# A change to a kernel

A Trainium2 kernel in Tile. Each change is traced through the code before it is run; then its result is given, and at the end why.

## The inputs

From the reference program:

~~~python
D_MODEL = 1024
BATCH = 1
SEQ = 512
DEPTH = 1
DEC_BATCH = 1
DEC_SEQ = 2048
PAST_LEN = 128
HEAD_DIM = 64
DIFF_HEADS = D_MODEL // (4 * HEAD_DIM)
DIFF_VDIM = 2 * HEAD_DIM
DIFF_WIDTH = DIFF_HEADS * DIFF_VDIM
SWA_HEADS = D_MODEL // (2 * HEAD_DIM)
SWA_KV_HEADS = SWA_HEADS // 4
SWA_GROUP = SWA_HEADS // SWA_KV_HEADS
SWA_WIDTH = SWA_HEADS * HEAD_DIM
MIX_WIDTH = DIFF_WIDTH + SWA_WIDTH
WINDOW = 128
BLOCK = 128
QBLOCK = 128
N_EXPERTS = 16
EXPERT_FF = 1024
CAPACITY_FACTOR = 2
ROPE_THETA = 10000.0
EPS = 1e-6
W_DQ = DIFF_HEADS * 2 * HEAD_DIM
W_DK = DIFF_HEADS * 2 * HEAD_DIM
W_DV = DIFF_WIDTH
W_SQ = SWA_HEADS * HEAD_DIM
W_SK = SWA_KV_HEADS * HEAD_DIM
W_SV = SWA_KV_HEADS * HEAD_DIM
IN_WIDTH = W_DQ + W_DK + W_DV + W_SQ + W_SK + W_SV
kernel_name = "hymba_diff_band_gqa_expert_choice_encoder"
_drawn_inputs = setup_inputs
def setup_inputs(seed: int = 0) -> dict:
    key = jax.random.key(seed)
    ks = jax.random.split(key, 24)
    f32 = jnp.float32
    nrm = lambda k, shape, s: jax.random.normal(k, shape, f32) * s
    gain = lambda k, shape: 1.0 + 0.05 * jax.random.normal(k, shape, f32)
    return {
        "x_prompt": nrm(ks[0], (BATCH, SEQ, D_MODEL), 1.0),
        "x_sample": nrm(ks[1], (DEC_BATCH, DEC_SEQ, D_MODEL), 1.0),
        "attn_norm": gain(ks[2], (DEPTH, D_MODEL)),
        "w_in": nrm(ks[3], (DEPTH, D_MODEL, IN_WIDTH), D_MODEL ** -0.5),
        "diff_q_norm": gain(ks[4], (DEPTH, HEAD_DIM)),
        "diff_k_norm": gain(ks[5], (DEPTH, HEAD_DIM)),
        "lambda_q1": nrm(ks[6], (DEPTH, HEAD_DIM), 0.1),
        "lambda_k1": nrm(ks[7], (DEPTH, HEAD_DIM), 0.1),
        "lambda_q2": nrm(ks[8], (DEPTH, HEAD_DIM), 0.1),
        "lambda_k2": nrm(ks[9], (DEPTH, HEAD_DIM), 0.1),
        "diff_subln": gain(ks[10], (DEPTH, DIFF_VDIM)),
        "swa_q_norm": gain(ks[11], (DEPTH, HEAD_DIM)),
        "swa_k_norm": gain(ks[12], (DEPTH, HEAD_DIM)),
        "swa_sink": nrm(ks[13], (DEPTH, SWA_HEADS), 0.5),
        "w_out": nrm(ks[14], (DEPTH, MIX_WIDTH, D_MODEL), MIX_WIDTH ** -0.5),
        "ffn_norm": gain(ks[15], (DEPTH, D_MODEL)),
        "w_router": nrm(ks[16], (DEPTH, D_MODEL, N_EXPERTS), D_MODEL ** -0.5),
        "w_gate": nrm(ks[17], (DEPTH, N_EXPERTS, D_MODEL, EXPERT_FF), D_MODEL ** -0.5),
        "w_up": nrm(ks[18], (DEPTH, N_EXPERTS, D_MODEL, EXPERT_FF), D_MODEL ** -0.5),
        "w_down": nrm(ks[19], (DEPTH, N_EXPERTS, EXPERT_FF, D_MODEL), EXPERT_FF ** -0.5),
    }
def setup_inputs(seed=0):
    import zlib
    import numpy as np
    out = dict(_drawn_inputs(seed))
    spreads = {}
    factors = {'lambda_q1': 87.24,
     'lambda_k2': 100.924,
     'swa_q_norm': 6.672,
     'swa_k_norm': 8.0,
     'swa_sink': 8.0,
     'lambda_k1': 3.313}
    for name, (base, spread) in spreads.items():
        noise = np.random.default_rng([zlib.crc32(name.encode()), seed]).standard_normal(out[name].shape)
        drawn = base * np.exp(spread * noise) if base else spread * noise
        out[name] = __import__('jax').numpy.asarray(drawn.astype(out[name].dtype))
    for name, factor in factors.items():
        out[name] = (out[name] * factor).astype(out[name].dtype)
    return out
~~~

## The kernel

This version passes the check below. Parts that the changes do not touch are left out, as marked.

~~~python
import math
from contextlib import ExitStack
import concourse.bass as bass
import concourse.tile as tile
from concourse import mybir
from concourse.masks import make_identity
F32 = mybir.dt.float32
F32R = mybir.dt.float32r
BF = mybir.dt.bfloat16
I32 = mybir.dt.int32
AF = mybir.ActivationFunctionType
OP = mybir.AluOpType
AX = mybir.AxisListType.X
PSUM = bass.MemoryType.PSUM
DRAM = bass.MemoryType.DRAM
P = 128
D = 1024
KD = D // P
HD = 64
NS, NP = 16, 4
# ... lines 21 to 23 left out
E = 16
CS, CP = 256, 64
# ... lines 26 to 62 left out
        after = [[] for _ in range(n)]
# ... lines 64 to 92 left out
def hybrid_encoder_kernel(tc, a, out_s, out_p):
    nc = tc.nc
    ctx = ExitStack()
    def pool(stack, name, bufs=1, space=None, side=None):
# ... lines 97 to 102 left out
    with ctx:
# ... lines 104 to 117 left out
        ident = cst.tile([P, P], F32, name="ident")
        ones = cst.tile([P, P], BF, name="ones")
# ... lines 120 to 126 left out
        pid_i = cst.tile([P, NS], I32, name="pid_i")
# ... lines 128 to 146 left out
        with ExitStack() as st:
# ... lines 148 to 157 left out
            ps = pool(st, "psA", 2, PSUM)
# ... lines 159 to 207 left out
            def rope_1(z, G, tab, b, sq_first=True, eng=nc.gpsimd):
# ... lines 209 to 218 left out
                nc.vector.tensor_tensor(t2[:, :n].rearrange("p (g t d) -> p g t d", t=2, d=32),
                                        z.rearrange("p (g t d) -> p g t d", t=2, d=32)[:, :, ::-1, :],
                                        gs[:, pb, :].rearrange("p (t d) -> p t d", t=2)[:, None].to_broadcast([P, G, 2, 32]),
                                        op=OP.mult)
                eng.tensor_tensor(t1[:, :n], t1[:, :n], t2[:, :n], op=OP.add)
# ... lines 224 to 226 left out
            def rope_2(r):
# ... lines 228 to 230 left out
                nc.vector.tensor_reduce(ss[:, :G], sq[:, :n].rearrange("p (g d) -> p g d", d=HD), axis=AX, op=OP.add)
                nc.vector.tensor_scalar(ss[:, :G], ss[:, :G], 1.0 / HD, epsx_all[:, b:b + 1], op0=OP.mult, op1=OP.add)
# ... lines 233 to 237 left out
            def rope_b(r, eng=nc.vector):
                t1, f, G = r
                v = t1[:, :G * HD].rearrange("p (g d) -> p g d", d=HD)
                eng.tensor_tensor(v, v, f[:, :G, None].to_broadcast([P, G, HD]), op=OP.mult)
            def split_pairs(pk, q, n):
                for h in range(n):
                    nc.tensor.transpose(pk[:, h, :], q[:, h * P:(h + 1) * P], ident)
                hl = wk.tile([P, HEADS, 2, P], F32R, name="hl")
                nc.scalar.activation(hl[:, :n, 0, :], pk[:, :n], AF.Copy)
# ... lines 247 to 253 left out
            def zt(tag="z"):
                return ps.tile([P, 512], F32, name=tag, tag=tag)
            def mm_k(z, xhl, w, k, n=512):
                mm3(z, xhl[0][:, k, :], xhl[1][:, k, :], w[0][k][:, :n], w[1][k][:, :n], k == 0, k == KD - 1)
            def proj(z, xhl, w, n=512, at=None):
                for k in range(KD):
                    mm_k(z, xhl, w, k, n)
                    if at is not None:
                        at(k)
# ... lines 263 to 272 left out
            make_identity(nc, ident)
            jp_i = one.tile([P, P], I32, name="jp_i")
            nc.gpsimd.iota(jp_i, pattern=[[1, P]], base=0, channel_multiplier=-1)
            io_i = one.tile([P, CS], I32, name="io_i", tag="misc")
            nc.gpsimd.iota(io_i, pattern=[[1, CS]], base=0, channel_multiplier=0)
            nc.gpsimd.iota(pid_i, pattern=[[0, NS]], base=0, channel_multiplier=1)
            nc.gpsimd.iota(bid_i, pattern=[[1, NS]], base=0, channel_multiplier=0)
            Z, R, X = {}, {}, {}
# ... lines 281 to 353 left out
            def consts_1():
                nc.vector.tensor_scalar(tri, jp_i, 0.0, None, op0=OP.is_gt)
                nc.vector.memset(ones, 1.0)
                nc.vector.tensor_copy(iota_s, io_i)
                nc.vector.tensor_copy(iota_p[:, :CP], io_i[:, :CP])
                nc.vector.tensor_copy(iota_p[:, CP:], io_i[:, :CP])
# ... lines 360 to 365 left out
            def consts_2(lam):
                nc.vector.tensor_scalar(nsink, nsink, -1.0, None, op0=OP.mult)
                nc.vector.tensor_scalar(subln8, subln8, 1.0 - LAM_INIT, None, op0=OP.mult)
                lam_e = one.tile([P, 2], F32, name="lam_e")
                for i in range(2):
                    nc.vector.tensor_mul(lam[:, 2 * i], lam[:, 2 * i], lam[:, 2 * i + 1])
                    nc.vector.tensor_reduce(lam_e[:, i:i + 1], lam[:, 2 * i], axis=AX, op=OP.add)
                nc.scalar.activation(lam_e, lam_e, AF.Exp)
                nc.vector.scalar_tensor_tensor(neglam, lam_e[:, 1:2], -LAM_INIT, lam_e[:, 0:1],
                                               op0=OP.add, op1=OP.subtract)
# ... lines 376 to 431 left out
            def values(b, z):
                v = wk.tile([P, 512], F32, name="vv", tag="vv")
                nc.scalar.activation(v, z, AF.Copy, scale=rstd_all[:, b:b + 1])
# ... lines 435 to 447 left out
            nc.vector.tensor_scalar(mask3[:, 0:P], jp_i, 0.0, NEG, op0=OP.is_lt, op1=OP.mult)
            nc.vector.tensor_scalar(mask3[:, 2 * P:], jp_i, 0.0, NEG, op0=OP.is_gt, op1=OP.mult)
            def store_k(b):
                t1, f, G = RK[b]
                kd = smp.tile([P, 2, 2, HD], F32, name="kd", bufs=2)
                nc.vector.tensor_tensor(kd, t1.rearrange("p (g d) -> p g d", d=HD)[:, :, None].to_broadcast([P, 2, 2, HD]),
                                        f[:, :G, None, None].to_broadcast([P, 2, 2, HD]), op=OP.mult)
                RK[b] = kd
            def store_k2(b):
                pk = ps1.tile([P, HEADS, P], F32, name="pk", tag="pk")
                for g in range(2):
                    nc.tensor.transpose(pk[:, g, :], RK[b][:, g].rearrange("p r d -> p (r d)"), ident)
                sl = b % RING
                tok = slice(sl * P, (sl + 1) * P)
                nc.scalar.activation(skT[:, :, 0, tok], pk[:, :2], AF.Copy)
# ... lines 463 to 469 left out
            def store_qi(b, i):
                half = [slice(r * HD, (r + 1) * HD) for r in range(2)]
                if i == 0:
                    pk = PS[b] = ps1.tile([P, HEADS, P], F32, name="pk", tag="pk")
                    for p in range(HEADS):
                        nc.tensor.transpose(pk[:, p, :], RQ[b][0][:, p * P:(p + 1) * P], ident)
                elif i == 1:
                    SQ[b] = sq2 if b % 2 else smp.tile([P, HEADS, 2, P], F32R, name="sqs", bufs=1)
                    for r in range(2):
                        nc.scalar.activation(SQ[b][half[r], :, r], PS[b][half[r]], AF.Copy)
                else:
                    qs, pk = SQ[b], PS.pop(b)
# ... lines 482 to 488 left out
            def band_s(b, h):
# ... lines 490 to 493 left out
                s = PS[b, h] = ps.tile([P, 3 * P], F32, name="bs")
                nc.tensor.matmul(s[:, :w], SQ[b][:, h, :], skT[:, g, 0, keys], start=True, stop=False)
                nc.tensor.matmul(s[:, :w], SQ[b][:, h, :], skT[:, g, 1, keys], start=False, stop=True)
            def band_m(b, h):
# ... lines 498 to 502 left out
                s = PS.pop((b, h))
                sm = SM[b, h] = smp.tile([P, 3 * P], F32, name="sm", bufs=7)
                nc.vector.tensor_tensor_reduce(sm[:, :w], s[:, :w], mask3[:, m0:m0 + w], scale=1.0,
                                               scalar=NEG, op0=OP.add, op1=OP.max, accum_out=M8[b][:, 4, h:h + 1])
            def band_p(b, c):
                m8 = M8[b]
                hs = slice(2 * c, 2 * c + 2)
                nc.vector.scalar_tensor_tensor(m8[:, 0, hs], m8[:, 4, hs], -SCALE, nsink[:, hs], op0=OP.mult, op1=OP.min)
                nc.vector.tensor_sub(m8[:, 1, hs], m8[:, 0, hs], nsink[:, hs])
            def band_e(b, h):
                w = window(b)[1] * P
                m8 = M8[b]
                sm = SM[b, h]
                nc.scalar.activation(sm[:, :w], sm[:, :w], AF.Exp, bias=m8[:, 0, h:h + 1], scale=SCALE,
                                     accum_out=m8[:, 2, h:h + 1])
# ... lines 518 to 524 left out
            def band_d(b, h):
                w = window(b)[1] * P
                sm = SM[b, h]
                nc.gpsimd.tensor_scalar(sm[:, :w], sm[:, :w], M8[b][:, 3, h:h + 1], 1.0, op0=OP.mult, op1=OP.mult)
            def band_t(b, h):
                nk = window(b)[1]
                p = PS[b, h] = ps.tile([P, 3, P], F32, name="bt")
                sm = SM.pop((b, h))
                for j in range(nk):
                    nc.tensor.transpose(p[:, j, :], sm[:, j * P:(j + 1) * P], ident)
            def band_h(b, h):
                nk = window(b)[1]
                c, i = divmod(h, 2)
                if i == 0:
                    PT[b, c] = ptp.tile([P, 2, 3, 2, P], F32R, name="pt")
                nc.scalar.activation(PT[b, c][:, 0, :nk, i], PS[b, h][:, :nk], AF.Copy)
            def band_l(b, h):
                nk = window(b)[1]
                c, i = divmod(h, 2)
                pt = PT[b, c]
                nc.vector.tensor_sub(pt[:, 1, :nk, i], PS.pop((b, h))[:, :nk], pt[:, 0, :nk, i].bitcast(F32))
            def band_v(b, c):
                lo_b, nk = window(b)
                g = c // 2
                pt = PT.pop((b, c))
# ... lines 550 to 552 left out
                for j in range(nk):
                    for s in range(2):
                        nc.tensor.matmul(PO[b, g][:, c % 2], SV[lo_b + j][:, g], pt[:, s, j],
                                         start=(n == 0), stop=(n == 2 * nk - 1))
                        n += 1
            def band_o(b, g, i):
                po = PO[b, g].rearrange("p c i t -> p (c i) t")
                if i == 0:
                    o = BO[b, g] = wk.tile([P, 4, P], F32, name="bo", tag="vv" if b < NB - 1 else "t2")
                    nc.scalar.activation(o[:HD], po[HD:], AF.Copy)
# ... lines 563 to 568 left out
            def kv_post(b, z):
# ... lines 570 to 572 left out
                nc.scalar.activation(v[:, :, 0], zv, AF.Copy, scale=rstd_all[:, b:b + 1])
                return r1, v, zv
            def kv_post2(b, r1, v, zv):
                nc.vector.scalar_tensor_tensor(v[:, :, 1], zv, rstd_all[:, b:b + 1], v[:, :, 0].bitcast(F32),
                                               op0=OP.mult, op1=OP.subtract)
# ... lines 578 to 581 left out
            def next_x(b, i):
# ... lines 583 to 586 left out
                nc.scalar.activation(xh[:, k], xr[b][:, k], AF.Copy)
# ... lines 588 to 590 left out
            def at(dt, f, *args):
                events.append((clock[0] + dt, len(events), f, args))
            def tick(dt):
                clock[0] += dt
                while True:
                    due = [e for e in events if e[2] is not None and e[0] <= clock[0]]
# ... lines 597 to 601 left out
            def part_k(b):
# ... lines 603 to 605 left out
                at(3, kv_post2, b, *kv)
                at(14, store_k, b)
                at(22, store_k2, b)
            def part_q(b):
# ... lines 610 to 612 left out
                at(10, rope_q, b, r1)
                at(14, lambda: rope_b(RQ[b], nc.gpsimd))
                at(34, store_q, b)
# ... lines 616 to 619 left out
            def band_ops(b, h):
                c, g, odd = h // 2, h // 4, h % 2
                s, m, t, pt, po, o = (b, h, "s"), (b, h, "m"), (b, h, "t"), (b, c, "pt"), (b, g, "po"), (b, g, "o")
                pm = [(b, i, "m") for i in (h - 1, h)]
                m8 = (b, "m8", c)
                ops = [(1, "pe", 0.32, [("q", b)], [s], ("bs", 2, s), band_s, h),
                       (1, "dve", 0.47, [s], [m], [("sm", 7, m)] + ([("m8", 2, (b, "m8"))] if h == 0 else []), band_m, h)]
# ... lines 627 to 633 left out
                ops += [(30, "pe", 0.33, [m], [t], ("bt", 2, t), band_t, h),
                        (30, "act", 0.45, [t], [pt], None if odd else ("pt", 2, pt), band_h, h),
                        (30, "dve", 0.47, [t], [pt], None, band_l, h)]
                if odd:
                    ops.append((38, "pe", 0.66, [pt], [po], ("po", 1, po) if c % 2 == 0 else None, band_v, c))
# ... lines 639 to 642 left out
            def band(b):
                for h in range(8):
                    for dt, _, _, _, _, _, f, *args in band_ops(b, h):
                        at(5 * h + dt, f, b, *args)
            def drain():
                left = {(f, args) for _, _, f, args in events if f is not None}
# ... lines 649 to 665 left out
            for b in range(1, NB):
                if b + 2 < NB:
                    xr[b + 2] = load_xr(b + 2)
                if b + 1 < NB:
                    for i in range(4):
                        at(4 + 8 * i, next_x, b + 1, i)
# ... lines 672 to 682 left out
        with ExitStack() as st:
# ... lines 684 to 707 left out
            def load_prompt(h):
                t = pp.tile([P, 6, NP * P], F32R, name="ph")
# ... lines 710 to 714 left out
                v = pp.tile([P, NP, P], F32, name="pv")
# ... lines 716 to 718 left out
            class Unit:
                small = False
                def __init__(u, n, h, i):
                    u.n, u.h, u.i, u.nb = n, h, i, NP if u.small else NS
# ... lines 723 to 737 left out
                def m(u, j):
# ... lines 739 to 741 left out
                    nc.vector.tensor_reduce(m[:, j % 2:j % 2 + 1], u.S[j], axis=AX, op=OP.max)
                    if j % 2:
                        nc.vector.tensor_scalar(m[:, 2:], m[:, 0:1], m[:, 1:2], -SCALE, op0=OP.max, op1=OP.mult)
                def exp(u, j):
                    c, half = divmod(j, 2)
                    if j == 0:
                        u.pr = {}
                        u.sm = wk.tile([P, 2, 2], F32, name="csum")
                    if half == 0:
                        u.pr[c] = pp.tile([P, NS * P], F32, name=f"p{c}", bufs=3 - c)
                    nc.scalar.activation(u.pr[c][:, half * 1024:(half + 1) * 1024], u.S.pop(j), AF.Exp,
                                         bias=u.mx[:, c, 2:], scale=SCALE, accum_out=u.sm[:, c, half:half + 1])
                def sums(u):
                    u.r = wk.tile([P, 2], F32, name="cr")
                    nc.vector.tensor_add(u.r, u.sm[:, :, 0], u.sm[:, :, 1])
                    u.ratio()
                def ratio(u):
                    u.rs = wk.tile([P, 2], F32, name="crs")
                    nc.vector.reciprocal(u.rs, u.r)
                    nc.vector.scalar_tensor_tensor(u.r[:, 1:2], u.r[:, 0:1], neglam, u.rs[:, 1:2], op0=OP.mult, op1=OP.mult)
                def combine_v(u):
                    p0, p1 = (u.pr[c][:, :VW] for c in range(2))
                    nc.vector.scalar_tensor_tensor(p0, p1, u.r[:, 1:2], p0, op0=OP.mult, op1=OP.add)
                def combine_p(u, i):
                    p0, p1 = (u.pr[c] if u.small else u.pr[c][:, VW:] for c in range(2))
                    if i == 0:
                        nc.gpsimd.tensor_scalar(p1, p1, u.r[:, 1:2], 1.0, op0=OP.mult, op1=OP.mult)
                    else:
                        nc.gpsimd.tensor_tensor(p0, p0, p1, op=OP.add)
                def t(u, g):
                    u.pt = ps1.tile([P, 4, P], F32, name="cpt")
                    for j in range(4):
                        kb = 4 * g + j
                        nc.tensor.transpose(u.pt[:, j, :], u.pr[0][:, kb * P:(kb + 1) * P], ident)
                def tc(u, g):
                    if g == 0:
                        u.aT = pp.tile([P, u.nb, P], F32, name="aT", bufs=2)
                    nc.scalar.activation(u.aT[:, 4 * g:4 * g + 4, :], u.pt, AF.Copy)
                def pv(u, g):
                    if g == 0:
                        u.po = ps1.tile([P, 512], F32, name="cpo")[:, :P]
                    for j in range(4):
                        kb = 4 * g + j
                        nc.tensor.matmul(u.po, u.aT[:, kb, :], u.values(kb), start=(kb == 0), stop=(kb == u.nb - 1))
                def fin(u, i):
                    if i == 0:
                        u.o = wk.tile([P, P], F32, name="co")
                        nc.vector.tensor_scalar(u.o, u.po, u.rs[:, 0:1], None, op0=OP.mult)
                    elif i == 1:
                        u.ss = wk.tile([P, 3], F32, name="css")
                        nc.scalar.activation(wk.tile([P, P], F32, name="csq", bufs=2), u.o, AF.Square,
                                             accum_out=u.ss[:, 0:1])
                    elif i == 2:
                        nc.vector.tensor_scalar(u.ss[:, 1:2], u.ss[:, 0:1], 1.0 / P, EPS, op0=OP.mult, op1=OP.add)
                    elif i == 3:
                        pow_mhalf(u.ss[:, 2:3], u.ss[:, 1:2], 1)
                    else:
                        nc.vector.scalar_tensor_tensor(u.o, u.o, u.ss[:, 2:3], subln8, op0=OP.mult, op1=OP.mult)
# ... lines 800 to 802 left out
                def plan(u, pl):
# ... lines 804 to 813 left out
                    op("r", "dve", 0.5, u.sums, r=p, w=[r[0]])
# ... lines 815 to 818 left out
                def plan_out(u, op, v, p):
                    t, a, o, f = (u, "t"), (u, "a"), (u, "o"), (u, "f")
                    for g in range(u.nb // 4):
# ... lines 822 to 826 left out
                    late = u.h == HEADS - 1 and u.i >= u.nb - 4
                    op("f", "pool" if late else "sp", 1.1 if late else 0.1, u.store, late, r=[f], w=[("st", u.n)])
            class Prompt(Unit):
# ... lines 830 to 834 left out
                def m(u):
                    u.mx = wk.tile([P, 2], F32, name="pmx")
                    nc.vector.tensor_reduce(u.mx, u.S, axis=AX, op=OP.max)
                    nc.vector.tensor_scalar(u.mx, u.mx, -SCALE, None, op0=OP.mult)
# ... lines 839 to 842 left out
                def exp(u):
                    u.pr = [pp.tile([P, NP * P], F32, name=f"p{c}") for c in range(2)]
                    u.r = wk.tile([P, 2], F32, name="cr")
                    for c in range(2):
                        nc.scalar.activation(u.pr[c], u.S[:, c], AF.Exp, bias=u.mx[:, c:c + 1], scale=SCALE,
                                             accum_out=u.r[:, c:c + 1])
                def start(u):
                    u.q()
                    u.m()
                    at(2, u.exp)
                    at(3, u.ratio)
                    for i in range(2):
                        at(3, u.combine_p, i)
                    at(11, u.t, 0)
                    at(11, u.tc, 0)
                    at(12, u.pv, 0)
                    for i, dt in enumerate((12, 12, 14, 14, 16)):
                        at(dt, u.fin, i)
                    at(16, u.store, False)
# ... lines 862 to 867 left out
            def split_wo_h(c, h, k):
                if h == k == 0:
                    new_wo(c)
                nc.scalar.activation(wo[c][:, 0, 4 * h + k], wo_raw[c, h][:, k * 512:(k + 1) * 512], AF.Copy)
# ... lines 872 to 890 left out
            def first_t():
                MT[0] = mt_tiles()
                first["t"] = ps1.tile([P, 4, P], F32, name="cpt")
                for k in range(4):
                    nc.tensor.transpose(first["t"][:, k, :], MX[0][0][:, k * P:(k + 1) * P], ident)
            def first_split(i):
                src = first["t"] if i < 2 else MX[0][1]
                hi, lo = (t[:, i // 2 * 4:i // 2 * 4 + 4] for t in MT[0])
                if i % 2 == 0:
                    nc.scalar.activation(hi, src, AF.Copy)
# ... lines 901 to 908 left out
            H, N2, NT_, MT, MX, RT, first = ({} for _ in range(7))
# ... lines 910 to 919 left out
            plan_queries(*stream.pop(0))
            plan_keys(0)
            plan_values(0)
            plan_queries(*stream.pop(0))
            plan_keys(1)
            late = NS * (HEADS - 1)
            for h in range(HEADS):
                for i in range(NS):
# ... lines 928 to 933 left out
                    if i % 4 == 3 and stream:
                        plan_queries(*stream.pop(0))
# ... lines 936 to 940 left out
                for h in range(2):
                    raw = ("wr", c, h)
                    pl.op(-1, "load", 3, load_wo, c, h, w=[raw], ring=("wr", 2, raw))
                    for k in range(0 if c else 4):
                        hi, n = ("wh", h, k), late + 4 + 4 * h + k
                        pl.op(n, "act", 0.6, split_wo_h, c, h, k, r=[raw, ("wh", 0, 0)], w=[hi], ring=None if h + k else ("kd0", 1, hi))
                        pl.op(n, "pool", 1.25, split_wo_l, c, h, k, nc.gpsimd, r=[raw, hi], w=[("wl", h, k)])
            for k in range(KD):
                pl.op(late + NS + 8, "pe", 0.64, first_out, k, r=[("wl", 1, 3), ("ms", 3 if k > 3 else 1)], w=["out"],
                      ring=None if k else ("s", 3, "out"))
            pl.op(late + NS + 8, "dve", 0.6, first_add, r=["out", "mx"])
            pl.run()
        affs = keep.tile([P, NS, E], F32, name="affs")
        affp = keep.tile([P, NP, E], F32, name="affp")
        slots = keep.tile([P, NS, E], F32, name="slots")
        slotp = keep.tile([P, NP, E], F32, name="slotp")
        auxs = keep.tile([P, NS, E, 5], BF, name="auxs")
        auxp = keep.tile([P, NP, E, 5], BF, name="auxp")
# ... lines 959 to 1001 stand in the diff
            cnt = wk.tile([P, E], BF, name="cnt" + nm, bufs=1)
            with nc.allow_low_precision(reason="sums of at most sixteen ones are exact"):
                nc.vector.tensor_reduce(cnt, m[:, 0].rearrange("p b e -> p e b"), axis=AX, op=OP.add)
            yield
            s0 = cnt_ps()[:, :2 * nb * E].rearrange("p (s b e) -> p s b e", s=2, e=E)
            nc.tensor.matmul(s0, tri, m, start=True, stop=False)
            for d in range(1, nb):
                nc.tensor.matmul(s0[:, :, d:], ones, m[:, :, :nb - d], start=False, stop=False)
            nc.tensor.matmul(s0[:, 1], ones, cnt[:, None, :].to_broadcast([P, nb, E]), start=False, stop=True)
            sel = wk.tile([P, 2, nb, E], F32, name="sel" + nm, bufs=1)
            for s in range(2):
                nc.vector.scalar_tensor_tensor(sel[:, s], s0[:, s], -4096.0, m[:, s], op0=OP.add, op1=OP.mult)
            nc.vector.scalar_tensor_tensor(slot, sel[:, 0], 4096.0, sel[:, 1], op0=OP.add, op1=OP.add)
            yield
        def places(aux, nb):
            nc.gpsimd.tensor_copy(aux[:, :, :, 0], pid_i[:, :nb, None].to_broadcast([P, nb, E]))
            nc.gpsimd.tensor_copy(aux[:, :, :, 1], bid_i[:, :nb, None].to_broadcast([P, nb, E]))
        def gate_parts(aff, aux, nb, nm):
            r = tk.tile([P, nb, E], F32, name="gres" + nm, bufs=1)
            nc.gpsimd.tensor_copy(aux[:, :, :, 2], aff)
            yield
            nc.gpsimd.tensor_sub(r, aff, aux[:, :, :, 2])
            yield
            nc.gpsimd.tensor_copy(aux[:, :, :, 3], r)
            yield
            nc.gpsimd.tensor_sub(r, r, aux[:, :, :, 3])
            yield
            nc.gpsimd.tensor_copy(aux[:, :, :, 4], r)
            yield
# ... lines 1031 to 1047 left out
        def w_split(part=None):
            if raws:
# ... lines 1050 to 1053 left out
                if part is None:
                    split_w(hi, lo, raw)
                else:
                    cs = slice(part * 512, (part + 1) * 512)
                    nc.scalar.activation(hi[:, cs], raw[:, cs], AF.Copy)
                    nc.gpsimd.tensor_sub(lo[:, cs], raw[:, cs], hi[:, cs].bitcast(F32))
                if part is None or part == 3:
                    raws.pop(0)
        NT = NTOK
        groups = [(0, P), (P, P), (2 * P, CP)]
        class Exp:
            pass
        def onehot_s(x, b0=0, b1=NS):
            if b0 == 0:
                oh = wrw.tile([P, 2048], F32, name="wraw").bitcast(BF) if x.e == 0 else wkE.tile([P, NS * CS], BF, name="oh", bufs=1)
                x.oh = oh.rearrange("p (b c) -> p b c", b=NS)
            for b in range(b0, b1):
                nc.vector.tensor_scalar(x.oh[:, b, :], iota_s, slots[:, b, x.e:x.e + 1], None, op0=OP.is_equal)
        def onehot_p(x):
            x.ohp = wkE.tile([P, NP, 2 * CP], BF, name="ohp", bufs=1)
            for b in range(NP):
                nc.vector.tensor_scalar(x.ohp[:, b, :], iota_p, slotp[:, b, x.e:x.e + 1], None, op0=OP.is_equal)
        def pick(x, g0, g1):
            e = x.e
            if g0 == 0:
                x.idx = tk.tile([P, 3], I32, name="idx", bufs=3)
                x.gate = tk.tile([P, 3], F32, name="gate", bufs=3)
                x.xes = {}
            pa = cnt_ps()
            pav = pa[:, :24].rearrange("p (g c) -> p g c", g=3)
            for gi in range(g0, g1):
                nb = NS if gi < 2 else NP
                for b in range(nb):
                    lhs = x.oh[:, b, gi * P:(gi + 1) * P] if gi < 2 else x.ohp[:, b, :]
                    rhs = (auxs if gi < 2 else auxp)[:, b, e, :]
                    nc.tensor.matmul(pav[:, gi, :5], lhs, rhs, start=(b == 0), stop=(b == nb - 1))
            gs = slice(g0, g1)
            ax = tk.tile([P, 3, 5], F32, name="ax", bufs=2)
            nc.vector.tensor_copy(ax[:, gs], pav[:, gs, :5])
            nc.vector.scalar_tensor_tensor(x.idx[:, gs], ax[:, gs, 1], float(P), ax[:, gs, 0], op0=OP.mult, op1=OP.add)
            nc.vector.tensor_reduce(x.gate[:, gs], ax[:, gs, 2:5], axis=AX, op=OP.add)
            if x.e == 0 and g0 == 0:
                xs = wrw.tile([P, 2048], F32, name="wraw")
            for gi in range(g0, g1):
                n = groups[gi][1]
                if x.e == 0 and gi < 2:
                    xe = x.xes[gi] = xs[:, gi * D:(gi + 1) * D]
                else:
                    xe = x.xes[gi] = wkE.tile([P, D], F32, name=f"xe{gi}", bufs=1)
                nc.gpsimd.indirect_dma_start(
                    out=xe[:n, :], out_offset=None, in_=(n2s_d if gi < 2 else n2p_d)[:, :],
                    in_offset=bass.IndirectOffsetOnAxis(ap=x.idx[:n, gi:gi + 1], axis=0))
        X = []
        for e in range(E):
            x = Exp()
# ... lines 1109 to 1115 stand in the diff
            pick(x, 0, 2)
        rest = ExitStack()
        pp = pool(rest, "hD", 2, side="right")
        with ExitStack() as st:
            wp = pool(st, "wD")
            wk = pool(st, "wkD", 2)
            ps = pss = ps1 = pool(st, "psD", 1, PSUM)
            def small_ps():
                return ps.tile([P, 512], F32, name="cpo")
            def cnt_ps():
                return ps.tile([P, 2, 512], F32, name="s")[:, 0]
            ffn_g = wp.tile([P, D], F32, name="ffn_g")
            wrr = wp.tile([P, KD, E], F32, name="wrr")
            wrh = tk.tile([P, KD, 2, E], F32R, name="wrh")
            def split_m(mx):
                hi, lo = mt_tiles()
                pt = ps.tile([P, 4, P], F32, name="cpt")
                for k in range(4):
                    nc.tensor.transpose(pt[:, k, :], mx[0][:, k * P:(k + 1) * P], ident)
                split_w(hi[:, :4], lo[:, :4], pt)
                nc.scalar.activation(hi[:, 4:], mx[1], AF.Copy)
# ... lines 1137 to 1140 left out
            def split_n(b):
                src = N2[b]
                pt = ps.tile([P, KD, P], F32, name="dpt")
                for k in range(KD):
                    nc.tensor.transpose(pt[:, k, :], src[:, k * P:(k + 1) * P], ident)
                hi = wk.tile([P, KD, P], F32R, name="nth", bufs=1)
                lo = wk.tile([P, KD, P], F32R, name="ntl", bufs=1)
                split_w(hi, lo, pt)
                NT_[b] = hi, lo
            def where(b):
                return (out_s, n2s_d, b, affs) if b < NS else (out_p, n2p_d, b - NS, affp)
            def outproj(b, c):
                mh, ml = MT[b]
                cs = slice(c * 512, (c + 1) * 512)
                o = ps.tile([P, 512], F32, name="do", bufs=2)
# ... lines 1156 to 1160 left out
            def norm2(b):
                out, n2d, r, aff = where(b)
# ... lines 1163 to 1165 left out
                n2 = tk.tile([P, D], F32, name="n2")
                nc.scalar.activation(n2, h, AF.Square, accum_out=s[:, 0:1])
                nc.vector.tensor_scalar(s[:, 1:2], s[:, 0:1], 1.0 / D, EPS, op0=OP.mult, op1=OP.add)
                pow_mhalf(s[:, 2:3], s[:, 1:2], 1)
                if slow(b):
                    nc.scalar.activation(n2, h, AF.Copy, scale=s[:, 2:3])
                    nc.gpsimd.tensor_mul(n2, n2, ffn_g)
                else:
                    nc.vector.scalar_tensor_tensor(n2, h, s[:, 2:3], ffn_g, op0=OP.mult, op1=OP.mult)
                nc.sync.dma_start(n2d[r * P:(r + 1) * P, :], n2)
                N2[b] = n2
            def router(b, pr=None):
                nh, nl = NT_[b]
                pr = small_ps() if pr is None else pr
                for j, n in enumerate((nh, nl)):
                    for k in range(KD):
                        nc.tensor.matmul(pr[:2 * E, :P], wrh[:, k].rearrange("p s e -> p (s e)"), n[:, k, :],
                                         start=(j == 0 and k == 0), stop=(j == 1 and k == KD - 1))
                lt = tk.tile([2 * E, P], F32, name="lt")
                nc.scalar.activation(lt, pr[:2 * E, :P], AF.Copy)
                RT[b] = pr, lt
            def router_2(b):
                out, n2d, r, aff = where(b)
                pr, lt = RT.pop(b)
                nc.tensor.transpose(pr[:, P:P + 2 * E], lt, ident[:2 * E, :2 * E])
                lg = tk.tile([P, E], F32, name="lg", bufs=2)
                sm = tk.tile([P, 4], F32, name="dsm", bufs=2)
                nc.vector.tensor_copy(lg, pr[:, P + E:P + 2 * E])
                nc.vector.tensor_add(lg, lg, pr[:, P:P + E])
                nc.vector.tensor_reduce(sm[:, 0:1], lg, axis=AX, op=OP.max)
                nc.vector.tensor_scalar(sm[:, 1:2], sm[:, 0:1], -1.0, None, op0=OP.mult)
# ... lines 1197 to 1202 stand in the diff
                for k in range(4):
# ... lines 1204 to 1210 stand in the diff
                    try:
                        next(gens[0])
                    except StopIteration:
# ... lines 1214 to 1222 stand in the diff
                if b + 1 < NB:
                    load_res(b + 1)
                if b == 0:
                    for j in range(HEADS * NP):
                        at(14 + 18 * j, lambda j=j: Prompt(0, j // NP, j % NP).start())
                    for h in range(2, HEADS):
                        at(72 * h - 50, load_prompt, h)
                if b == NS + 1:
                    rest.close()
                    wsp = pool(ctx, "wsE", 3, side="right")
                if b >= 1:
                    if slow(b - 1):
                        at(12, split_n, b - 1)
# ... lines 1236 to 1246 stand in the diff
                    at(14, next, parts, None)
                if b == 2:
                    at(3, places, auxs, NS)
                    at(9, places, auxp, NP)
                if NS < b < NB - 1:
                    for i in range(4):
                        at(1 + 4 * i, w_split, i)
                if b == 0:
                    tick(8)
                else:
                    outproj(b, 0)
                if b >= 1 and not slow(b - 1):
                    split_n(b - 1)
                tick(1)
                if b + 1 < NB:
                    MT[b + 1] = split_m(MX[b + 1])
                tick(1)
                outproj(b, 1)
                norm2(b)
# ... lines 1266 to 1268 left out
            while gens:
                slot()
        stay.close()
        pst = pool(ctx, "psT", 1, PSUM)
        def cnt_ps():
            return pst.tile([P, 512], F32, name="cnt")
        with ExitStack() as st:
            wk = wkE = pool(st, "wkE", 2)
            xp = pool(st, "xE", 2)
            ps = pool(st, "psE", 2, PSUM)
# ... lines 1279 to 1281 left out
            def first_turn(x, q):
                if q < 4:
                    pt = ps.tile([P, 2, 2 * P], F32, name="pt0", tag=f"gu{q % 2}")
                    ks, ts = slice(2 * q, 2 * q + 2), slice(0, 2 * P)
                else:
                    pt = ps.tile([P, KD, CP], F32, name="pt0", tag="dn")
                    ks, ts = slice(0, KD), slice(2 * P, NT)
                for i, k in enumerate(range(ks.start, ks.stop)):
                    for gi, (t0, n) in enumerate(groups):
                        if ts.start <= t0 < ts.stop:
                            t0 -= ts.start
                            nc.tensor.transpose(pt[:, i, t0:t0 + n], x.xes[gi][:n, k * P:(k + 1) * P], ident[:n, :n])
                if q == 4:
                    x.xp = xp.tile([P, KD, 2 * CP], F32R, name="xp", bufs=1)
                    x.hp = xp.tile([P, KD, 2 * CP], F32R, name="hp", bufs=1)
                    split_w(x.xp[:, :, :CP], x.xp[:, :, CP:], pt)
                else:
                    split_w(x.xh[:, ks, ts], x.xl[:, ks, ts], pt)
            def turn(x, k):
                if k == 0:
                    new_x(x)
                pt = ps.tile([P, 512], F32, name="pt", bufs=1)
                for gi, (t0, n) in enumerate(groups):
                    nc.tensor.transpose(pt[:, t0:t0 + n], x.xes[gi][:n, k * P:(k + 1) * P], ident[:n, :n])
                nc.scalar.activation(x.xh[:, k, :], pt[:, :NT], AF.Copy)
                nc.vector.tensor_sub(x.xl[:, k, :], pt[:, :NT], x.xh[:, k, :].bitcast(F32))
            def gate_up(x, f, n, mid, step):
                wh, wl = split.pop((x.e, f))
# ... lines 1310 to 1312 left out
                for s in range(2):
                    p = ps.tile([P, 512], F32, name=f"gu{s}")
                    for k in range(KD):
                        mm3(p[:, :n], wh[:, s, k, :], wl[:, s, k, :], x.xh[:, k, :n], x.xl[:, k, :n], k == 0, k == KD - 1)
                        step()
# ... lines 1318 to 1323 left out
                nc.scalar.activation(x.hh[:, f, :n], hr[:, :n], AF.Copy)
# ... lines 1325 to 1327 left out
            def gate_up_p(x, f):
                wh, wl = (w.rearrange("p (s k f) -> p k s f", s=2, f=P) for w in split.pop((x.e, f)))
                p = ps.tile([P, 512], F32, name="dn")[:, :2 * P]
# ... lines 1331 to 1333 left out
                g = x.g = wk.tile([P, 2 * P], F32, name="gup", bufs=1)[:CP]
                nc.scalar.activation(g, p[CP:], AF.Copy)
                nc.vector.tensor_add(g, g, p[:CP])
            def gate_up_p2(x, f):
                pt = ps.tile([P, 512], F32, name="pt0", tag="dn")
                for s in range(2):
                    nc.tensor.transpose(pt[:, s * CP:(s + 1) * CP], x.g[:, s * P:(s + 1) * P], ident[:CP, :CP])
                hr = wk.tile([P, NT], F32, name="hr")[:, :CP]
                nc.scalar.activation(hr, pt[:, :CP], AF.Silu)
                nc.vector.tensor_mul(hr, hr, pt[:, CP:2 * CP])
                nc.scalar.activation(x.hp[:, f, :CP], hr, AF.Copy)
                nc.vector.tensor_sub(x.hp[:, f, CP:], hr, x.hp[:, f, :CP].bitcast(F32))
            def down_p(x, half):
                if half == 0:
                    x.yp = tk.tile([P, D], F32, name="n2")
                p = ps.tile([P, 512], F32, name="dn")
                for q in range(2):
                    wh, wl = split.pop((x.e, FC + 2 * half + q))
# ... lines 1352 to 1357 left out
                nc.vector.tensor_scalar(x.yp[:, half * 512:(half + 1) * 512], p, x.gate[:, 2:3], None, op0=OP.mult)
            def down(x, half, ngr=3, step=lambda: None):
                ws = [split.pop((x.e, FC + 2 * half + q)) for q in range(2)]
                if half == 0:
                    x.ys = [wk.tile([P, D], F32, name=f"y{gi}", bufs=1) for gi in range(ngr)]
                for gi in range(ngr):
                    p = ps.tile([P, 512], F32, name="dn")
                    for f in range(KD):
# ... lines 1366 to 1374 left out
                        step()
                    if gi != 1 or ngr == 2:
                        w_split()
                        w_load()
                    nc.vector.tensor_scalar(x.ys[gi][:, half * 512:(half + 1) * 512], p, x.gate[:, gi:gi + 1], None, op0=OP.mult)
            def scatter(idx, y, out):
                nc.gpsimd.indirect_dma_start(out=out, out_offset=bass.IndirectOffsetOnAxis(ap=idx, axis=0),
                                             in_=y, in_offset=None, compute_op=OP.add)
            def scatter_s(x):
                for gi in range(2):
                    scatter(x.idx[:, gi:gi + 1], x.ys[gi], out_s)
            def scatter_p(x, y):
                for hf in range(2):
                    scatter(x.idx[:CP, 2:3], y[hf * CP:(hf + 1) * CP, :], out_p)
            def last_block(x, y):
                b = NB - 1
                hi, lo = (xp.tile([P, KD, NT], F32R, name=n)[:, :, :P] for n in ("xeh", "xel"))
                for g in range(2):
                    pt = ps.tile([P, 4, P], F32, name="pt0", tag="dn")
                    for k in range(4):
# ... lines 1395 to 1407 stand in the diff
                pick(x, 2, 3)
                onehot_p(y)
                yield
                pick(y, 0, 2)
                yield
                yield
                first_turn(x, 4)
                yield
                pick(y, 2, 3)
                yield
                yield
                yield
                for k in range(KD):
                    turn(y, k)
                    yield
            def new_h(x):
                x.hh = xp.tile([P, KD, NT + CP], F32R, name="hh", bufs=1)
                x.hl = xp.tile([P, KD, 2 * P], F32R, name="hl", bufs=1)
            x, y = X[:2]
# ... lines 1427 to 1434 left out
            for f in range(FC):
                for t in (4, 12):
                    at(t, next, lb, None)
                for i in range(4):
                    at(2 + 4 * i, w_split, i)
                at(15, w_load)
                gate_up(x, f, 2 * P, lambda: None, lambda: tick(1))
            for half in range(2):
                for t in range(2, 33, 5):
                    at(t, next, lb, None)
# ... lines 1445 to 1448 left out
            for e in range(1, E):
# ... lines 1450 to 1452 left out
                for f in range(FC):
                    def mid():
                        if y is not None and f >= 4:
# ... lines 1456 to 1458 left out
                        if y is not None and f == 0:
                            onehot_s(y)
                            onehot_p(y)
                        if y is not None and f == 2:
# ... lines 1463 to 1468 left out
                    if y is not None and f >= 4:
# ... lines 1470 to 1483 left out
_OUTS = [((NP * P, D), "float32"), ((NS * P, D), "float32")]
def _layout(inputs):
    import numpy as np
    v = {k: np.asarray(x) for k, x in inputs.items()}
    x = np.ascontiguousarray(np.concatenate([v["x_sample"][0], v["x_prompt"][0]], axis=0))
# ... lines 1489 to 1497 left out
    gu = np.stack([v["w_gate"][0], v["w_up"][0]], axis=0)
# ... lines 1499 to 1502 left out
    ang = np.concatenate([ang, ang], axis=-1).astype(np.float64)
    sgn = np.where(np.arange(HD) < HD // 2, -1.0, 1.0)
# ... lines 1505 to 1507 left out
def kernel(**inputs):
    import numpy as np
    import concourse.bacc as bacc
    from concourse.bass_utils import run_bass_kernel_spmd
# ... lines 1512 to 1522 left out
~~~

## The check

Each version is built for the chip and then run in the instruction-level simulator with its race detector on. The run must end, and the outputs must be finite and agree with the reference within bounds. A version can fail by a data race, a semaphore race, a deadlock, NaN or inf, wrong values, a read of memory that it has not written, or a refusal by the build. The simulator fills memory that was never written with NaN and refuses most reads of bytes that still belong to an earlier tile. Tile gives a tile its slot at its first write; tiles of one tag take their slots in the order in which the code first writes them, while other ready work may be reordered; a deadlock over slots is found when the kernel is built. The race detector takes semaphore waits and drains, with what follows from them, as order. Queue order serves between TensorE's matmuls and transposes, except in the row-tile case below; on another engine it does not order a compute instruction's write after an earlier compute instruction's read, whatever the distance. It also counts as data races, when nothing orders them, two engines on one PSUM bank and 32-partition quadrant, reads included; two matmuls from different row tiles of one tiling mode into one bank and quadrant; and two Pool instructions in which different Q7 cores both read or both write the same 16 partitions, the cores being counted from each operand's start partition. A wait on an engine's compute instruction covers its earlier compute instructions. Most reads of SBUF or PSUM bytes last written under another tensor's name are refused, padding included.

## Change 1, to the kernel above

~~~diff
--- before.py
+++ after.py
@@ -959,43 +959,54 @@
         tk = pool(ctx, "topk", side="right")
         bits = 3
         nj = (1 << bits) - 1
-        steps = tk.tile([P, 30 // bits, nj], I32, name="steps")
-        def choose(aff, slot, nb, C, nm):
+        ni = 30 // bits
+        Q = nj * E
+        affsT = tk.tile([P, NS * P], F32, name="affsT")
+        affpT = tk.tile([P, NP * P], F32, name="affpT")
+        flags = tk.tile([P, NS * P], mybir.dt.uint8, name="flags")
+        steps = tk.tile([P, ni], I32, name="steps")
+        same = tk.tile([P, Q], BF, name="same")
+        def choose_consts():
+            d = wk.tile([P, Q], I32, name="same_i", bufs=1)
+            nc.gpsimd.iota(d, pattern=[[1, Q]], base=0, channel_multiplier=-1)
+            nc.vector.tensor_scalar(d, d, E - 1, None, op0=OP.bitwise_and)
+            nc.vector.tensor_scalar(same, d, 0.0, None, op0=OP.is_equal)
+            nc.vector.tensor_scalar(steps, pid_i[:, :ni], 4, None, op0=OP.arith_shift_right)
+            nc.vector.tensor_scalar(steps, steps, 1.0, None, op0=OP.add)
+            for i in range(ni):
+                nc.vector.tensor_scalar(steps[:, i:i + 1], steps[:, i:i + 1], 30 - bits * (i + 1), None,
+                                        op0=OP.logical_shift_left)
+        def choose(aff, affT, slot, nb, C, nm):
             wk = tk
-            th = wk.tile([P, E], I32, name="th" + nm, bufs=1)
-            cand = wk.tile([P, nj, E], I32, name="cand" + nm, bufs=1)
-            cmp = wk.tile([P, 8 * nb * E], BF, name="cmp" + nm, bufs=1)
-            cmp = cmp[:, :nj * nb * E].rearrange("p (j b e) -> p j b e", j=nj, b=nb)
-            t = wk.tile([P, nj, E], F32, name="t" + nm, bufs=1)
-            r = wk.tile([P, E], I32, name="r" + nm, bufs=1)
-            base = wk.tile([P, nj, E], I32, name="base" + nm, bufs=1)
+            th = wk.tile([P, 1], I32, name="th" + nm, bufs=1)
+            cand = wk.tile([P, 1], I32, name="cand" + nm, bufs=1)
+            base = wk.tile([P, 1], I32, name="base" + nm, bufs=1)
+            r = wk.tile([P, 1], I32, name="r" + nm, bufs=1)
+            cnt = wk.tile([P, 1], F32, name="cn" + nm, bufs=1)
+            ge = wk.tile([P, 1], BF, name="ge" + nm, bufs=1)
             nc.vector.memset(th, 0)
-            cf = cand.bitcast(F32)
-            def over(x):
-                return x[:, None, :].to_broadcast([P, nj, E])
-            for i in range(30 // bits):
+            for i in range(ni):
                 bit = 30 - bits * (i + 1)
-                step = steps[:, i, :, None].to_broadcast([P, nj, E])
-                if i == 0:
-                    nc.vector.tensor_tensor(cand, over(th), step, op=OP.bitwise_or)
-                else:
-                    nc.vector.tensor_tensor(cand, over(r), base, op=OP.bitwise_or)
-                nc.vector.tensor_tensor(cmp, aff[:, None].to_broadcast([P, nj, nb, E]),
-                                        cf[:, :, None, :].to_broadcast([P, nj, nb, E]), op=OP.is_ge)
                 if i:
-                    nc.vector.tensor_tensor(th, th, r, op=OP.bitwise_or)
+                    nc.vector.tensor_scalar(cand[:Q], base[:Q], r[:Q], None, op0=OP.bitwise_or)
+                cf = (cand if i else steps[:, :1]).bitcast(F32)
+                nc.vector.tensor_scalar(flags[:Q, :nb * P], affT[:Q], cf[:Q], None, op0=OP.is_ge, op1=OP.add, accum_out=cnt[:Q])
+                if i:
+                    nc.vector.tensor_scalar(th[:Q], th[:Q], r[:Q], None, op0=OP.bitwise_or)
                 if bit:
-                    nc.vector.tensor_tensor(base, over(th), steps[:, i + 1, :, None].to_broadcast([P, nj, E]),
-                                            op=OP.bitwise_or)
+                    nc.vector.tensor_scalar(base[:Q], th[:Q], steps[:Q, i + 1:i + 2], None, op0=OP.bitwise_or)
+                nc.vector.tensor_scalar(ge[:Q], cnt[:Q], float(C), float(1 << bit), op0=OP.is_ge, op1=OP.mult)
                 yield
-                cv = cnt_ps()[:, :nj * E].rearrange("p (j e) -> p j e", e=E)
-                for b in range(nb):
-                    nc.tensor.matmul(cv, ones, cmp[:, :, b, :], start=(b == 0), stop=(b == nb - 1))
-                nc.vector.tensor_scalar(t, cv, float(C), float(1 << bit), op0=OP.is_ge, op1=OP.mult)
-                with nc.allow_low_precision(reason="sums of at most seven equal powers of two are exact"):
-                    nc.vector.tensor_reduce(r, t.rearrange("p j e -> p e j"), axis=AX, op=OP.add)
-            nc.vector.tensor_tensor(th, th, r, op=OP.bitwise_or)
-            thb = th.bitcast(F32)[:, None, :].to_broadcast([P, nb, E])
+                cv = cnt_ps()
+                nc.tensor.matmul(cv[:Q, :1], same[:Q], ge[:Q], start=True, stop=True)
+                nc.vector.tensor_copy(r[:Q], cv[:Q, :1])
+            nc.vector.tensor_scalar(th[:Q], th[:Q], r[:Q], None, op0=OP.bitwise_or)
+            yield
+            pt = cnt_ps()
+            nc.tensor.transpose(pt[:, :Q], th.bitcast(F32)[:Q].to_broadcast([Q, P]), ident[:Q, :Q])
+            thb = wk.tile([P, E], F32, name="thb" + nm, bufs=1)
+            nc.vector.tensor_copy(thb, pt[:, :E])
+            thb = thb[:, None, :].to_broadcast([P, nb, E])
             m = wk.tile([P, 2, nb, E], BF, name="gteq" + nm, bufs=1)
             nc.vector.tensor_tensor(m[:, 0], aff, thb, op=OP.is_gt)
             nc.vector.tensor_tensor(m[:, 1], aff, thb, op=OP.is_equal)
@@ -1109,7 +1120,7 @@
             x.e = e
             X.append(x)
         def first_sample(x):
-            yield from choose(affs, slots, NS, CS, "s")
+            yield from choose(affs, affsT, slots, NS, CS, "s")
             for b in range(0, NS, 8):
                 onehot_s(x, b, b + 8)
                 yield
@@ -1197,6 +1208,13 @@
                 nc.scalar.activation(lg, lg, AF.Exp, bias=sm[:, 1:2], accum_out=sm[:, 2:3])
                 nc.vector.reciprocal(sm[:, 3:4], sm[:, 2:3])
                 nc.vector.tensor_scalar(aff[:, r, :], lg, sm[:, 3:4], None, op0=OP.mult)
+                many = RT[b] = tk.tile([P, nj, E], F32, name="many", bufs=1)
+                nc.vector.tensor_scalar(many, lg[:, None, :].to_broadcast([P, nj, E]), sm[:, 3:4], None, op0=OP.mult)
+            def router_3(b, pt=None):
+                out, n2d, r, aff = where(b)
+                pt = small_ps() if pt is None else pt
+                nc.tensor.transpose(pt[:Q, :P], RT.pop(b).rearrange("p j e -> p (j e)"), ident)
+                nc.scalar.activation((affsT if b < NS else affpT)[:Q, r * P:(r + 1) * P], pt[:Q, :P], AF.Copy)
             bcast_row(ffn_g, a["ffn_norm"], D)
             nc.sync.dma_start(wrr, a["w_router"].rearrange("(k p) e -> p k e", p=P))
             for h in range(2):
@@ -1204,7 +1222,7 @@
                     split_wo_h(1, h, k)
                     split_wo_l(1, h, k, nc.vector)
             split_w(wrh[:, :, 0, :], wrh[:, :, 1, :], wrr)
-            SLOTS = (3, 8, 12, 17), (3, 8, 12, 17), (2, 6, 10, 12, 14, 17)
+            SLOTS = (2, 7, 12, 17), (4, 9, 14), (1, 6, 11, 14, 16, 17)
             gens = []
             def slot():
                 if gens:
@@ -1214,9 +1232,7 @@
                         gens.pop(0)
             for h in range(2):
                 load_prompt(h)
-            for i in range(30 // bits):
-                for j in range(nj):
-                    at(40 + i, nc.gpsimd.memset, steps[:, i, j:j + 1], (j + 1) << (30 - bits * (i + 1)))
+            at(40, choose_consts)
             for b in range(NB):
                 if b + 2 < NB:
                     MX[b + 2] = load_mx(b + 2)
@@ -1236,11 +1252,15 @@
                     t = 15 if slow(b - 1) else 13
                     at(t, router, b - 1)
                     at(t + 2, router_2, b - 1)
+                    if b < NS:
+                        at(t + 7, router_3, b - 1)
                     if b == NS:
                         gens.append(first_sample(X[0]))
                         parts = gate_parts(affs, auxs, NS, "s")
+                        at(17, router_3, b - 1)
                         at(17, slot)
                 if b > NS:
+                    at(1, router_3, b - 2) if b > NS + 1 else None
                     for t in SLOTS[b - NS - 1]:
                         at(t, slot)
                     at(9, next, parts, None)
@@ -1395,13 +1415,16 @@
                         nc.tensor.transpose(pt[:, k, :], N2[b][:, (4 * g + k) * P:(4 * g + k + 1) * P], ident)
                     split_w(hi[:, 4 * g:4 * g + 4], lo[:, 4 * g:4 * g + 4], pt)
                 NT_[b] = hi, lo
+                router_3(b - 1, ps.tile([P, 512], F32, name="pt", bufs=1))
                 yield
                 router(b, ps.tile([P, 512], F32, name="pt", bufs=1))
                 yield
                 router_2(b)
                 for _ in gate_parts(affp, auxp, NP, "p"):
                     pass
-                yield from choose(affp, slotp, NP, CP, "p")
+                router_3(b, ps.tile([P, 512], F32, name="pt", bufs=1))
+                yield
+                yield from choose(affp, affpT, slotp, NP, CP, "p")
                 onehot_p(x)
                 onehot_s(y)
                 yield
~~~

### Trace

1. Hunks in order.
   - Hunk 1: adds `affsT` [128,2048] F32, `affpT` [128,512] F32, `flags` uint8, `steps` [128,10] I32 and `same` [128,112] BF in `tk`. Adds `choose_consts` and rewrites the threshold search with (j,e) on 112 partitions. Search PSUM still comes from `cnt_ps()`.
   - Hunk 2: `first_sample` passes `affsT`.
   - Hunk 3: `router_2` also writes `many` [128,7,16], left in `RT[b]`. `router_3` transposes it through a "cpo" bank into a column block of `affsT` or `affpT`. `SLOTS` changes.
   - Hunk 4: the 70 memsets become `at(40, choose_consts)`.
   - Hunk 5: schedules `router_3`.
   - Hunk 6: `last_block` calls `router_3` twice, has one more yield, and passes `affpT`.

2. Constants. `bits`=3, `nj`=7, `ni`=10, `Q`=112, and partition q = 16j+e. `channel_multiplier=-1` gives `d` = col − p, from −127 to 111. Masking with 15 leaves 0 exactly when col ≡ p mod 16, in two's complement too, so `same` is 1 for equal e and is symmetric. `pid_i[:, :ni]` fits the 16-column `pid_i`; shift 4 gives j, plus one gives 1..8, shifted by 27, 24, ..., 0. The largest value is 8·2^27 = 2^30 in unused partitions 112–127. The Trainium skill's page on DVE scalar operands says bit operations are raw and exact, with an immediate as a raw 32-bit pattern. `+ 1.0` is exact at this size. `wk` inside `choose_consts` is the enclosing variable, which is `wkD` when the event fires.

3. Search, i=0. `cf = steps[:, :1].bitcast(F32)` is (j+1)<<27. Could `cand` be read unwritten? No: the conditional picks `steps` for i=0, and from i=1 on `cand[:Q]` is written first. `flags[:Q, :2048]` gets 0 or 1, and `accum_out=cnt[:Q]` sums at most 2048 in F32, exactly. `op1=OP.add` with a `None` scalar has to be taken as the accumulator's reduction. The DVE pages describe `tensor_scalar` with an accumulator output, but the Trainium skill does not say how the builder spells it; a small build risk stays.

4. Does `r` mean the same as before? `ge` is 0 or 2^27, exact in bf16. The matmul `same[:Q]` × `ge[:Q]` has K=112, M=112, N=1, and sums the seven j of one e: at most 7·2^27 = 939524096, exact in F32 and below 2^31. `tensor_copy(r[:Q], cv[:Q, :1])` casts from PSUM to I32. Counts fall as j rises, so passes × 2^bit is the chosen digit, as in the removed reduce, and it reaches every partition of that e.

5. Middle trip, i=4 (bit 15): `cand = base | r` uses `base` = th(0..2)|steps[4] and `r` with digit 3. Then `th |= r` takes digit 3, `base = th | steps[:, 5]` follows, and `r` is overwritten by digit 4. Digits do not overlap. At i=9, bit=0, no `base` is formed and `steps[:, 10]` is never indexed; shift and factor are 0 and 1. After the loop `th |= r` adds the last digit. `r[:Q]` and `steps[:Q, i+1:i+2]` are 4-byte pointer scalars in raw-bit mode, which the same page allows bit for bit. Nothing wrong here.

6. Turning `th` back. Input [112,128] with step 0, identity [112,112], output `pt[:, :112]` on 128 partitions: `pt[m,q] = th[q]`. The first 16 columns are j=0, e=0..15. Is it exact? It is an fp32 PE transpose with fp32 output, and the PSUM page says transposes write the input dtype uncast. Step 0 lies within the array's listed column-step range. `thb` then feeds the unchanged `is_gt` and `is_equal`. `aff` and `many` come from the same `lg` and the same `sm[:, 3:4]` with the same multiply, so equality with the transposed copies is bitwise.

7. Who writes `affsT[:112]` in full before the first search? In blocks b=1..15, `at(t + 7, router_3, b - 1)` covers 0..14; b=16 adds `at(17, router_3, b - 1)` for 15. `router_2` there is at 15 or 17 and was appended earlier, and `slot` at 17 is appended later. Event tuples carry time and index; the selection line is left out, but both keys fit this order. All 16 column blocks precede the first `flags` write in code, and Tile makes the dependency.

8. Prompt blocks: b=18 runs `router_3(16)`, b=19 runs `router_3(17)`, and `last_block` runs 18 and, after `router_2(19)`, 19. Each pop meets the `many` stored by `router_2`. All four blocks of `affpT` are written before `choose(affp, affpT, ...)`.

9. Could `many` with `bufs=1`, or the "cpo" bank, form a cycle? Danger would be `router_3` allocating "cpo" between `router` and `router_2`, since `router_2` still writes the older `pr`. `router` is at 13 or 15, `router_2` two later. Offset 20 or 22 falls at about 2 or 4 of the next block if a block is about 18 ticks; that length is inferred from the prompt spacing of 18, with the final ticks left out. The other calls are at 17 after `router_2`, and at 1. Prompt `pv` and `fin 0` share one tick, so `cpo` is used up there. `many` is read by `router_3(b)` before `router_2(b+1)` writes it. No cycle.

10. Banks in the search: `cv`, `pt` and `s0` come from the single "s" (later "cnt") slot, each written and read within one step, so no tile is held over a yield with another pending. In `last_block`, "pt" goes to `router_3(18)`, `router(19)` until `router_2`, then `router_3(19)`. No other "pt" user is due until `turn(y, k)`. K=112 from partition 0 shares no bank with a different row tile at the same time, since tiles rotate with releases.

11. Generator lengths. `choose` goes from 12 to 13 yields, and `first_sample` to 15. New slots: 1+4+3+6 = 14, the rest taken by `while gens: slot()`. `pick(x, 0, 2)` comes in that tail, after the six `parts` calls. `last_block` goes from 31 to 33 yields, while the printed calls are 16+14 = 30. Even the passing code needs its 31st call for `turn(y, 7)`, so a further advance stands in left-out lines. Whether that is a full drain or a fixed call is not printed; a fixed one would leave `y.xh` k=7 unwritten. Left as a risk.

12. Space in `tk`: removed per call are 64+448+4096+448+64+448 = 5568 B for "s" and 2496 B for "p", plus steps 280 B. Added are 8192+2048+2048+40+224+448 B and small tiles, about 13.2 KB. Net growth is near 5 KiB; the total cannot be formed from the printed lines.

13. New operands: ACT copies PSUM to SBUF on 112 partitions; Pool gets only an `iota` into SBUF; all starts are at partition 0, so no two-quadrant DVE pair arises. Partitions 112–127 of `affsT`, `flags`, `cand`, `r` and `ge` are never written and every read stops at `:Q`.

14. Weighing: no certain fault was found. The riskiest new access is the first `affT[:Q]` read, closed by `at(17, router_3, b - 1)` standing before `at(17, slot)`. What remains is space, the accumulator spelling, and the two extra yields. The forecast is a pass.

Verdict before the run: it passes the check (chance of passing: 77 in 100).

### Result

The version passed the check. It also gave the right result on a Trainium2 chip.

## Why change 1 passed

A near version read memory that it had not written, or went out of bounds:

~~~text
RuntimeError: Attempt to read data for sbuf tensor affpT_14508 (id: 1708) accessed memory that's potentially conflicting with
  - vd_11526 (line 700, 
~~~

From that version to this one:

~~~diff
--- before.py
+++ after.py
@@ -1416,4 +1416,5 @@
                     split_w(hi[:, 4 * g:4 * g + 4], lo[:, 4 * g:4 * g + 4], pt)
                 NT_[b] = hi, lo
+                router_3(b - 1, ps.tile([P, 512], F32, name="pt", bufs=1))
                 yield
                 router(b, ps.tile([P, 512], F32, name="pt", bufs=1))
~~~

The easiest place to break is the read in `nc.vector.tensor_scalar(flags[:Q, :nb * P], affT[:Q], ...)`. For the prompt it takes all 512 columns of `affpT`, and only `router_3` writes them, 128 columns per block.

The loop has `at(1, router_3, b - 2) if b > NS + 1 else None`. With `NS` = 16 this fires at b = 18 and 19, for blocks 16 and 17. `last_block` handles block 19 after `router_2(b)`. Block 18, columns 256 to 383, therefore depends on one line: `router_3(b - 1, ps.tile([P, 512], F32, name="pt", bufs=1))`.

The near version differs only by lacking that line. Its message refuses a read of `affpT` as "potentially conflicting" with a tile named `vd`. That fits the missing quarter: bytes never written under `affpT` still belong to the earlier tile. The message is cut off and prints no columns; the count of blocks gives them. The deciding rule is the check's refusal of bytes last written under another tensor's name.

The line also stands early enough: it pops block 18's `many` before `router_2(b)` writes that single-slot tile again. `choose` follows later.

The trace in hindsight. Step 8 decided it, naming blocks 16 to 19 and block 18's writer in `last_block`. Step 14 instead ranked the `affsT` line as riskiest; the near run broke on `affpT`.

False: step 1, "Hunk 6: `last_block`": the diff has seven hunks, and this is the seventh, because the `SLOTS` edit is a hunk of its own. False: step 6, "the array's listed column-step range": the skill page on the tensor engine gives −1,023 to 1,024 as a condition of Fast Weight Load, which excludes FP32. False: step 11, "from 31 to 33 yields" and "needs its 31st call for `turn(y, 7)`": the printed `last_block` has 30 yields before the change and 32 after, so the earlier code reaches `turn(y, 7)` on its 30th call and the new code on its 32nd; the difference of two stands.

The pass settles the space sum of step 12, the accumulator spelling of step 3 and the two extra yields of step 11. Steps 7, 9 and 11 rested partly on left-out lines; step 9's block length of about 18 was a guess.

To carry over. When a change stages per-block results into one wide tile that a later step reads whole, list every block index against the call that writes it, especially where a pipelined loop hands its last blocks to separate tail code.
